# A change to a kernel

A Trainium2 kernel in raw Bass. Each change is traced through the code before it is run; then its result is given, and at the end why.

## The inputs

From the reference program:

~~~python
D_MODEL = 1024
BATCH = 1
SEQ = 128
DEPTH = 2
DEC_BATCH = 1
DEC_SEQ = 512
PAST_LEN = 128
GRID_W = 64
ATT_HEADS = 8
ATT_QK_DIM = 64
ATT_V_DIM = 2 * ATT_QK_DIM
ATT_QK_WIDTH = ATT_HEADS * 2 * ATT_QK_DIM
ATT_WIDTH = ATT_HEADS * ATT_V_DIM
ROPE_BASE = 10000.0
ROPE_AXIS_DIM = ATT_QK_DIM // 2
Q_BLOCK = 128
CONV_WIDTH = D_MODEL
CONV_K = 3
REC_HEADS = 8
REC_DK = 128
REC_DV = D_MODEL // REC_HEADS
REC_KW = REC_HEADS * REC_DK
REC_WIDTH = REC_HEADS * REC_DV
REC_CHUNK = 32
N_BRANCH = 3
PEER_HEADS = 8
PEER_N_KEYS = 128
PEER_N_EXPERTS = PEER_N_KEYS * PEER_N_KEYS
PEER_KEY_DIM = 256
PEER_HALF = PEER_KEY_DIM // 2
PEER_TOPK = 16
PEER_BLOCK = 128
LN_EPS = 1e-5
DEEPNORM_ALPHA = (2 * DEPTH) ** 0.25
DEEPNORM_BETA = (8 * DEPTH) ** -0.25
IN_SIZES = (ATT_QK_WIDTH, ATT_QK_WIDTH, ATT_WIDTH,
            CONV_WIDTH, CONV_WIDTH, CONV_WIDTH,
            REC_KW, REC_KW, REC_KW, REC_WIDTH, REC_WIDTH,
            N_BRANCH * D_MODEL)
W_IN_COLS = sum(IN_SIZES)
~~~

The reference program's inputs, by name, type and shape:

~~~text
x_prompt: float32 [1, 128, 1024]
x_sample: float32 [1, 512, 1024]
c: float32 [1, 1024]
cache_attn_k: float32 [1, 2, 128, 8, 128]
cache_attn_v: float32 [1, 2, 128, 8, 128]
state_hgrn: float32 [1, 2, 2, 8, 128, 128]
c_ctx: float32 [1024]
mod_w: float32 [2, 1024, 6144]
mod_b: float32 [2, 6144]
w_in: float32 [2, 1024, 14336]
attn_lambda: float32 [2, 4, 64]
attn_subln: float32 [2, 128]
conv_w: float32 [2, 3, 1024]
conv_b: float32 [2, 1024]
rec_lb: float32 [2, 2, 1024]
rec_norm: float32 [2, 128]
w_branch: float32 [2, 3, 1024, 1024]
w_out: float32 [2, 1024, 1024]
ln_g: float32 [2, 2, 1024]
ln_b: float32 [2, 2, 1024]
peer_wq: float32 [2, 1024, 2048]
peer_keys: float32 [2, 8, 2, 128, 128]
peer_u: float32 [2, 16384, 1024]
peer_v: float32 [2, 16384, 1024]
~~~

## The kernel

This version passes the check below. Parts that the changes do not touch are left out, as marked.

~~~python
import itertools
import math
from contextlib import ExitStack, contextmanager
import numpy as np
import concourse.bass as bass
from concourse import mybir
F32 = mybir.dt.float32
F32R = mybir.dt.float32r
U32 = mybir.dt.uint32
ALU = mybir.AluOpType
ACT = mybir.ActivationFunctionType
AX = mybir.AxisListType
P = 128
D = 1024
KT = D // P
DEPTH = 2
# ... lines 17 to 19 left out
NB = TOK // P
# ... lines 21 to 26 left out
EXPERTS = 128 * 128
PH = 8
TOPK = 16
EPS = 1e-5
ALPHA = (2 * DEPTH) ** 0.25
LOWEST = -3.0e38
# ... lines 33 to 38 left out
def fresh(name):
    return f"{name}_{next(COUNT)}"
class Steps:
    def __init__(self, eng, sem, base=0):
        self.eng, self.sem, self.base, self.n = eng, sem, base, 0
    def mark(self, ins):
        self.n += 1
        ins.then_inc(self.sem, 1)
        return self.base + self.n
    def __call__(self, ins):
        self.eng.wait_ge(self.sem, self.mark(ins))
# ... lines 50 to 63 left out
        self.engine, self.evac, self.after_on, self.after, self.after_all = engine, evac, after_on, after, after_all
# ... lines 65 to 67 left out
        self.rows, self.out_split, self.column, self.ident = rows, out_split, column, ident
# ... lines 69 to 95 left out
def projections(nc, name, jobs, ring, beside=None, then=None):
# ... lines 97 to 266 left out
def mod_bias(T, l, i, n=1):
    return T["mod_b"][l, i:i + n].rearrange("a i p n -> p (a i) n")
def mod_store(eng, T, l, i, pieces, stored, n=1):
    rows = T["mod_rows"][l, :, CHUNK * i:CHUNK * (i + n)].rearrange("a q (i g n) -> g (a q) i n", g=MOD_GROUPS, n=P)
# ... lines 271 to 280 left out
    high, low = h_split
    with ExitStack() as ctx:
        def sb(name, shape, dt=F32):
            return ctx.enter_context(nc.sbuf_tensor(fresh(name), shape, dt))
        lb_in, rows = sb("lb_in", [2, DEPTH, D]), sb("lb_out", [2, DEPTH, 2, D])
        top, total, sel = sb("lb_top", [2, 1, D]), sb("lb_total", [2, D]), sb("lb_sel", [2, DEPTH])
# ... lines 287 to 289 left out
        flat = [t[:].rearrange("p k t -> p (k t)") for t in (main, room[0], room[1])]
# ... lines 291 to 388 left out
def merge_jobs(nc, l, T, branch, h_split, branch_split, sig, merged_t, merged_split=None):
# ... lines 390 to 429 left out
        out_split = [ctx.enter_context(nc.sbuf_tensor(fresh(f"conv_out_{part}"), [P, KT, TOK], F32R)) for part in ("high", "low")]
# ... lines 431 to 471 left out
        def sb(name, shape):
            return ctx.enter_context(nc.sbuf_tensor(fresh(name), shape, F32))
        self.nc, self.T, self.one = nc, T, bass.ds(l, 1)
        self.cos, self.sin, self.turned = o_tok[:, 0, 0:LAT], o_tok[:, 0, LAT:2 * LAT], o_tok[:, 1, 0:LAT]
# ... lines 476 to 480 left out
        T, tables, lam = self.T, self.S[0], self.S[1]
# ... lines 482 to 499 left out
        V = self.nc.vector
# ... lines 501 to 509 left out
        def sb(name, shape):
            return ctx.enter_context(nc.sbuf_tensor(fresh(name), shape, F32))
# ... lines 512 to 534 left out
        def sb(name, shape):
            return ctx.enter_context(nc.sbuf_tensor(fresh(name), shape, F32))
# ... lines 537 to 541 left out
        ps_s = ctx.enter_context(nc.psum_tensor(fresh("att_ps_s"), [P, 2, 1024], F32))
# ... lines 543 to 547 left out
        def where(n):
            return n // BLOCKS, n % BLOCKS
# ... lines 550 to 611 left out
                def turn(n):
                    pe.wait_ge(mixed, n + 1)
                    if n:
                        pe.wait_ge(pt_ready, n)
                    for kb in range(width(n) // P):
                        last = nc.tensor.transpose(ps_t[:, kb * P:(kb + 1) * P], prob[n % 2][:, 0, kb * P:(kb + 1) * P], ident[:])
                    last.then_inc(transposed, 1)
# ... lines 619 to 703 left out
        def sb(n, shape):
            return ctx.enter_context(nc.sbuf_tensor(fresh(f"{name}_{n}"), shape, F32))
# ... lines 706 to 716 left out
        V, ms_done, root_done = self.nc.vector, self.S[1], self.S[2]
# ... lines 718 to 741 left out
        def sb(name, shape, dt=F32):
            return ctx.enter_context(nc.sbuf_tensor(fresh(f"scan{d}_{name}"), shape, dt))
# ... lines 744 to 750 left out
        self.nc, self.T, self.d, self.lb, self.rows, self.kk, self.head = nc, T, d, lb, rows, kk, head
# ... lines 752 to 754 left out
        T, d, head = self.T, self.d, self.head
# ... lines 756 to 825 left out
def recurrent_out(nc, l, T, h_split, o_tok, sig, merged_t, ring, ident):
    with ExitStack() as ctx:
        branch_split = [ctx.enter_context(nc.sbuf_tensor(fresh(f"rec_out_{part}"), [P, KT, TOK], F32R)) for part in ("high", "low")]
# ... lines 829 to 835 left out
        def times_gate(c):
            def after(step, m, half):
                for j in range(2):
                    h = 4 * c + 2 * half + j
                    at = slice(h * P, (h + 1) * P)
                    last = nc.vector.scalar_tensor_tensor(o_tok[:, m, at], o_tok[:, m, at], beside.rstd[:, m * HEADS + h:m * HEADS + h + 1],
# ... lines 842 to 847 left out
        turn = Turn(o_tok, branch_split, beside.column[:, 0:1], ident)
# ... lines 849 to 852 left out
        self.gate, self.gate_rows, self.turn = gate, gate_rows, turn
        self.residual, self.x_rows, self.products = residual, x_rows, products
# ... lines 855 to 882 left out
def attention_out(nc, l, T, h_split, o_tok, sig, merged_t, x_tok, norm, rows, ring, ident):
    with ExitStack() as ctx:
        branch_split = [ctx.enter_context(nc.sbuf_tensor(fresh(f"att_out_{part}"), [P, KT, TOK], F32R)) for part in ("high", "low")]
# ... lines 886 to 889 left out
        turn = Turn(o_tok, branch_split, beside.column[:, 0:1], ident)
# ... lines 891 to 923 left out
def scan(nc, l, T, d, q_t, i_tok, kk, o_tok, ring, ident, then, head):
# ... lines 925 to 928 left out
    SUB, COMPS = 32, 6
    CW = COMPS * SUB
    XW = LEVELS + 1
    LAST = LEVELS * P
    PAIRS, GP, BLOCK_PAIRS = UNITS // 2, G // 2, HEADS // 2
    OFF = 512
# ... lines 935 to 937 left out
    with ExitStack() as ctx:
        def sb(name, shape, dt=F32):
            return ctx.enter_context(nc.sbuf_tensor(fresh(f"scan{d}_{name}"), shape, dt))
# ... lines 941 to 943 left out
        sides = [r[:].rearrange("p k n -> p (k n)") for r in ring]
# ... lines 945 to 948 left out
        part, summed = sb("part", [P, 2 * CW]), sb("summed", [P, 2, SUB])
# ... lines 950 to 957 left out
        def where(n):
            return blocks[n // HEADS], n % HEADS
# ... lines 960 to 977 left out
        with stage(nc, "sc_in", "sc_gate", "sc_ln", "sc_high", "sc_low", "sc_span", "sc_exped", "sc_turned", "sc_kdec",
# ... lines 979 to 997 left out
            def _(pe):
                def turn(g):
                    x = turn_item(g)
                    ps = ps_d[x % 2]
                    if g:
                        pe.wait_ge(low_done, g)
                        pe.wait_ge(rest_ready, g)
                    if x >= 2:
                        pe.wait_ge(exped, x - 1)
                    for m, lfp in enumerate((lf_high, lf_low)):
                        nc.tensor.matmul(ps[:, 0:W], suffix[:], lfp[g % 2][:], start=m == 0, stop=m == 1)
                    for h in range(G):
                        last = nc.tensor.transpose(ps[:, 512 + h * P:512 + (h + 1) * P], cols(group(kk, g), h), ident[:])
                    last.then_inc(spans, 1)
# ... lines 1012 to 1026 left out
                def pairs(q):
# ... lines 1028 to 1031 left out
                    for j in range(2):
# ... lines 1033 to 1037 left out
                        def far(t, width, a, s):
                            at = OFF + j * P + t * SUB
# ... lines 1040 to 1105 left out
            def _(act):
# ... lines 1107 to 1120 left out
                def side(g, first, last):
# ... lines 1122 to 1154 left out
            def _(dve):
                step = Steps(dve, dve_steps)
                V = nc.vector
                def low(g):
                    dve.wait_ge(high_done, g)
                    low_part(nc, lf_low[g % 2][:], lf[:], lf_high[g % 2][:]).then_inc(low_done, 1)
# ... lines 1161 to 1165 left out
                def side_of(q):
                    at = q % GP * 2 * XW * P
# ... lines 1168 to 1174 left out
                def assemble(q):
# ... lines 1176 to 1179 left out
                    full = [P, 2, P // SUB, SUB]
# ... lines 1181 to 1184 left out
                def carry(q):
                    b, at = heads(q)
# ... lines 1187 to 1198 left out
                    for j in range(2):
                        mine = state[:, at.start + j * P:at.start + (j + 1) * P]
                        last = V.scalar_tensor_tensor(mine, mine, decay[:, q % 4 * 2 + j:q % 4 * 2 + j + 1], s[:, j * P:(j + 1) * P], ALU.mult, ALU.add)
# ... lines 1202 to 1208 left out
                for q in range(PAIRS):
# ... lines 1210 to 1214 left out
                    if q % GP == 0 and g + 2 < GROUPS:
                        low(g + 2)
                    assemble(q)
# ... lines 1218 to 1230 stand in the diff
            piece = small[i][:, used[i]:used[i] + size]
            used[i] += size
            return piece if len(shape) == 1 else piece.rearrange("p (a n) -> p a n", a=shape[0])
# ... lines 1234 to 1237 left out
        diag = [carve(1, P) for _ in range(DIAGS)]
        lists, cand = carve(1, 2, P), carve(1, TOPK * TOPK)
        hit = carve(1, 2, TOPK * TOPK).rearrange("p a (i j) -> p a i j", i=TOPK)
        w_high, w_low = ([sb(f"ex_{n}{j}", [P, KT, HALF], F32R) for j in range(2)] for n in ("wh", "wl"))
        index = [sb(f"ex_index{j}", [P, TOPK], U32) for j in range(4)]
        centred = [sb(f"ex_centred{j}", [P, TOPK]) for j in range(4)]
        dot = [sb(f"ex_dot{j}", [P, TOPK]) for j in range(2)]
# ... lines 1245 to 1250 stand in the diff
        best, pos = sb("ex_best", [P, TOPK]), sb("ex_pos", [P, TOPK], U32)
        part_u, part_f = sb("ex_partu", [P, 2, TOPK], U32), sb("ex_partf", [P, 2, TOPK])
        num = sb("ex_num", [P, 2, TOPK])
        iota, base = sb("ex_iota", [P, TOPK]), sb("ex_base", [P, DEPTH])
# ... lines 1255 to 1260 left out
        goes_on = w_next is not None
        FIRST, POOL_BLOCKS = (PH - 1) * NB, (2, 3)
        ps_y = [ctx.enter_context(nc.psum_tensor(fresh(f"ex_ps_y{j}"), [P, D], F32)) for j in range(2)]
        ps_q = ctx.enter_context(nc.psum_tensor(fresh("ex_ps_q"), [P, 2, 2 * P], F32))
        ps_s = ctx.enter_context(nc.psum_tensor(fresh("ex_ps_s"), [P, 512], F32))
        ps_h = ctx.enter_context(nc.psum_tensor(fresh("ex_ps_h"), [P, D], F32))
        LEAD = 3
        def where(n):
            return n // NB, n % NB
        def query_job(n):
# ... lines 1271 to 1282 stand in the diff
            new_psum = [ps_h, ps_y[(units - 2) % 2]]
            @block.sync
            def _(sp):
                def weights(h):
                    sp.wait_ge(low_done, h)
                    sp.dma_start(raw, query_weights(T, l, h)).then_inc(raw_in, 16)
                sp.dma_start(iota[:], T["iota"]).then_inc(loaded, 16)
                sp.dma_start(base[:], T["base"]).then_inc(loaded, 16)
# ... lines 1291 to 1301 left out
                def residual_in(b):
# ... lines 1303 to 1305 left out
                    sp.dma_start(x_tok[:, b, :], middle(b)).then_inc(x_in, 16)
                for b in range(3):
                    residual_in(b)
                sp.wait_ge(scored, units)
                sp.dma_start(g_first, T["ln_g"][bass.ds(l, 1), 0, :].to_broadcast([P, D])).then_inc(first_gb, 16)
                sp.wait_ge(routed, units)
                sp.dma_start(b_first, T["ln_b"][bass.ds(l, 1), 0, :].to_broadcast([P, D])).then_inc(first_gb, 16)
                for j, row in enumerate(("ln_g", "ln_b")):
                    sp.dma_start(gb[:, j, :], T[row][bass.ds(l, 1), 1, :].to_broadcast([P, D])).then_inc(gb_in, 16)
# ... lines 1315 to 1323 stand in the diff
                for b in range(NB):
                    sp.wait_ge(x_done, b + 1)
                    sp.dma_start(x_to(b), x_tok[:, b, :]).then_inc(stored, 16)
# ... lines 1327 to 1352 stand in the diff
                for b in POOL_BLOCKS if goes_on else ():
                    x, h = x_tok[:, b, :], h_new[:, b, :]
                    pool.wait_ge(x_done, b + 1)
                    tail(nc.gpsimd.tensor_tensor(h, x, vec[:, 0, 1, :], ALU.mult))
                    nc.gpsimd.tensor_tensor(h, h, vec[:, 0, 0, :], ALU.add).then_inc(h_by_pool, 1)
# ... lines 1358 to 1403 stand in the diff
                head = Steps(dve, head_steps)
                def centre(b):
                    V.tensor_scalar(n_tok[:, b, :], r_tok[:, b, :], mv[:, b, 0:1], root[:, b:b + 1], ALU.subtract, ALU.mult).then_inc(n_done, 1)
# ... lines 1407 to 1411 left out
                def head_low_of(b):
                    cols = slice(b * P, (b + 1) * P)
                    dve.wait_ge(h_high, b + 1)
                    low_part(nc, h_split[1][:, :, cols], head_psum[b % 2][:].rearrange("p (k t) -> p k t", k=KT), h_split[0][:, :, cols]).then_inc(h_low, 1)
                def gather_sum(n):
                    h, b = where(n)
                    dve.wait_ge(v_used, TOPK * (n + 1))
                    if n == 0:
                        dve.wait_ge(kept, 16 * NB)
                    if h == 0:
                        V.tensor_copy(y_tok[:, b, :], ps_y[n % 2][:]).then_inc(y_out, 1)
                    else:
                        V.tensor_tensor(y_tok[:, b, :], y_tok[:, b, :], ps_y[n % 2][:], ALU.add).then_inc(y_out, 1)
# ... lines 1425 to 1432 left out
                def residual(b):
                    x, y = x_tok[:, b, :], y_tok[:, b, :]
                    if b == 0:
                        dve.wait_ge(gate_in, 32)
                    dve.wait_ge(y_out, FIRST + b + 1)
                    tail(V.tensor_tensor(y, y, gate[:, b // (NB - 1), :], ALU.mult))
                    tail(V.scalar_tensor_tensor(x, x, ALPHA, y, ALU.mult, ALU.add))
                    for half in range(2):
                        tail(V.bn_stats(stats[:, b, 6 * half:6 * half + 6], x_tok[:, b, half * 512:(half + 1) * 512]))
                    tail(V.bn_aggr(mv[:, b, :], stats[:, b, :]))
                    V.tensor_scalar(mv[:, b, 1:2], mv[:, b, 1:2], EPS, None, ALU.add).then_inc(var_done, 1)
                def inverse(part, b0, b1):
                    dve.wait_ge(root_done, part + 1)
                    tail(V.reciprocal(root[:, b0:b1], root[:, b0:b1]))
                def normal_rows(b):
                    x = x_tok[:, b, :]
                    if b == 0:
                        dve.wait_ge(gb_in, 32)
                    tail(V.scalar_tensor_tensor(x, x, mv[:, b, 0:1], gb[:, 0, :], ALU.subtract, ALU.mult))
                    V.scalar_tensor_tensor(x, x, root[:, b:b + 1], gb[:, 1, :], ALU.mult, ALU.add).then_inc(x_done, 1)
                def modulated(b):
# ... lines 1454 to 1457 left out
                def behind_dot(n, s):
                    if n == units - 2:
                        if s in (5, 7):
                            again((s - 5) // 2)
                        if s in (9, 12):
                            residual(s // 3 - 3)
                    if n == units - 1:
                        if s == 1:
# ... lines 1466 to 1479 stand in the diff
                    dve.wait_ge(new_high, b + 1)
                    low_part(nc, h_split[1][:, :, cols], new_psum[b % 2][:].rearrange("p (k t) -> p k t", k=KT), h_split[0][:, :, cols]).then_inc(new_low, 1)
                dve.wait_ge(head_root, 1)
# ... lines 1483 to 1489 left out
                head_low_of(1)
                centre(3)
                centre(4)
# ... lines 1493 to 1547 stand in the diff
                def high(h):
                    if h:
                        act.wait_ge(raw_in, 16 * h)
                    if h >= 2:
                        act.wait_ge(asked, 3 * (h - 1))
                    act.activation(w_high[h % 2][:], raw if h else raw_first, ACT.Copy).then_inc(high_done, 1)
                def turn(n):
                    job = query_job(n)
                    b = where(n)[1]
                    width = 2 * P if b < NB - 1 else P
                    act.wait_ge(asked, job + 1)
                    if n == 0:
                        act.wait_ge(n_done, NB)
                    if n >= 5:
                        act.wait_ge(scored, n - 3 if b < NB - 1 else n - 2)
                    act.activation(q_t[job % 2][:, :, 0:width], ps_q[:, :, 0:width], ACT.Copy).then_inc(turned, 1)
                def rows_of(n):
# ... lines 1565 to 1570 stand in the diff
                                   ACT.Copy).then_inc(h_high, 1)
                def roots(blocks, b0, b1):
                    act.wait_ge(var_done, blocks)
                    act.activation(root[:, b0:b1], mv[:, b0:b1, 1], ACT.Sqrt).then_inc(root_done, 1)
# ... lines 1575 to 1579 left out
                turn(0)
                head_high_of(2)
                head_high_of(3)
# ... lines 1583 to 1634 stand in the diff
                    pe.wait_ge(turned, job + 1)
                    if n:
                        pe.wait_ge(listed, n)
                    toks = slice(b % 2 * P, (b % 2 + 1) * P) if b < NB - 1 else slice(0, P)
                    for a in range(2):
# ... lines 1640 to 1649 stand in the diff
                    if b >= 2:
                        pe.wait_ge(h_low, b - 1)
                    for k in range(KT):
                        last = nc.tensor.transpose(head_psum[b % 2][:, k * P:(k + 1) * P], h_tok[:, b, k * P:(k + 1) * P], ident[:])
                    last.then_inc(h_turned, 1)
                def new_turn(b):
                    if b in POOL_BLOCKS:
                        pe.wait_ge(h_by_pool, POOL_BLOCKS.index(b) + 1)
# ... lines 1658 to 1664 stand in the diff
                        pe.wait_ge(new_low, b - 1)
                    for k in range(KT):
# ... lines 1667 to 1681 left out
                pe.wait_ge(h_low, 5)
                for n in range(units):
# ... lines 1684 to 1697 stand in the diff
    return lambda b: x_rows[b * P:(b + 1) * P, :]
def trunk(nc, T, depth=DEPTH, stop=None):
    with ExitStack() as ctx:
        def sb(name, shape, dt=F32):
            return ctx.enter_context(nc.sbuf_tensor(fresh(name), shape, dt))
        ident = sb("ident", [P, P])
        main = sb("main", [P, KT, TOK])
        rooms = [sb(f"room{i}", [P, KT, PAD]) for i in range(2)]
        h_split = [sb(f"h_{part}", [P, KT, TOK], F32R) for part in ("high", "low")]
        ring = [sb(f"ring{i}", [P, KT, CHUNK]) for i in range(2)]
        norm = sb("norm_stats", [P, NB, 12]), sb("norm_mv", [P, NB, 2])
        def flat(t):
            return t[:].rearrange("p k t -> p (k t)")[:, 0:KT * TOK]
        def by_token(t):
            return flat(t).rearrange("p (b n) -> p b n", b=NB)
# ... lines 1713 to 1720 stand in the diff
        begin(nc, T, h_split, ident, ring, main, rooms)
        for l in range(depth):
# ... lines 1723 to 1725 left out
            attention(nc, l, T, h_split, by_token(rooms[0]), by_token(rooms[1]), ring, ident)
            attention_out(nc, l, T, h_split, by_token(rooms[0]), by_channel(rooms[1]), main, by_token(rooms[1]), norm, rows, ring, ident)
# ... lines 1728 to 1734 stand in the diff
    levels = np.zeros((2, P, LEVELS + 1, P), np.float32)
    mask = np.zeros((2, P, LEVELS + 1, P), np.float32)
# ... lines 1737 to 1747 left out
    for p in range(P):
        at = p // 32 * 32
# ... lines 1750 to 1756 left out
    for c in range(P):
        axis, place = (c % QK) // half, c % half
# ... lines 1759 to 1769 left out
def layouts(a):
# ... lines 1771 to 1780 left out
    return {
# ... lines 1782 to 1785 left out
        "mod_w": chunks(a["mod_w"])[[*range(DEPTH), 0]], "mod_b": mod_b[[*range(DEPTH), 0]], "w_in": w_in_chunks, "w_first": w_in_chunks[[*range(DEPTH), 0], RQ], "lam": a["attn_lambda"],
        "subln": a["attn_subln"], "conv": conv.reshape(DEPTH, 4, KT, P).transpose(0, 3, 2, 1), "rec_lb": a["rec_lb"],
# ... lines 1788 to 1794 stand in the diff
SCRATCH = {"x_rows": (TOK, D), "mod_rows": (DEPTH + 1, 2, 6 * D), "mod_silu": (P, KT, 32), "lb_rows": (2, DEPTH, 2, D)}
def build(nc, arrays, depth=DEPTH, stop=None):
# ... lines 1797 to 1814 left out
~~~

## The check

Each version is built for the chip and then run in the instruction-level simulator with its race detector on. The run must end, and the outputs must be finite and agree with the reference within bounds. A version can fail by a data race, a semaphore race, a deadlock, NaN or inf, wrong values, a read of memory that it has not written, or a refusal by the build. The simulator fills memory that was never written with NaN and refuses most reads of bytes that still belong to an earlier tile.

## Change 1, to the kernel above

~~~diff
--- before.py
+++ after.py
@@ -1218,13 +1218,14 @@
                     if q:
                         carry(q - 1)
                 carry(PAIRS - 1)
-def experts(nc, l, T, h_split, h_tok, y_tok, r_tok, norm, early, small, ident, u_in, v_in, ring, middle, x_to, w_next):
+def experts(nc, l, T, h_split, h_tok, y_tok, r_tok, norm, early, small, ident, uv_in, ring, middle, x_to, w_next):
     units = NB * PH
     with ExitStack() as ctx:
         def sb(name, shape, dt=F32):
             return ctx.enter_context(nc.sbuf_tensor(fresh(name), shape, dt))
-        U_SLOTS = V_SLOTS = DIAGS = 8
-        u_row, v_row = ([room[:].rearrange("p k n -> p (k n)")[:, s * D:(s + 1) * D] for room in rooms for s in range(4)] for rooms in (ring, early))
+        SLOTS = DIAGS = 8
+        pair_row = [room[:].rearrange("p k n -> p (k n)")[:, s * 2 * D:(s + 1) * 2 * D] for room in (*ring, *early) for s in range(2)]
+        u_row, v_row = ([row[:, side * D:(side + 1) * D] for row in pair_row] for side in range(2))
         used = [0, 0]
         def carve(i, *shape):
             size = math.prod(shape)
@@ -1245,6 +1246,7 @@
         act_v = [sb(f"ex_act{j}", [P, TOPK]) for j in range(2)]
         soft = [sb(f"ex_soft{j}", [P, TOPK]) for j in range(2)]
         total = [sb(f"ex_total{j}", [P, 1]) for j in range(2)]
+        share = [sb(f"ex_share{j}", [P, TOPK]) for j in range(2)]
         wgt = [sb(f"ex_w{j}", [P, TOPK]) for j in range(2)]
         top, top_i = sb("ex_top", [P, 2, TOPK]), sb("ex_topi", [P, 2, TOPK], U32)
         top_f = sb("ex_topf", [P, 2, TOPK])
@@ -1271,12 +1273,12 @@
             h, b = where(n)
             return 3 * h + b // 2
         with stage(nc, "ex_in", "ex_wraw", "ex_high", "ex_low", "ex_asked", "ex_turned", "ex_scored", "ex_udone", "ex_vdone", "ex_gelu",
-                   "ex_wgt", "ex_diagd", "ex_yout", "ex_going", "ex_dve", "ex_routed", "ex_recip", "ex_picking", "ex_listed", "ex_rows",
+                   "ex_wgt", "ex_diagd", "ex_yout", "ex_going", "ex_dve", "ex_routed", "ex_recip", "ex_share", "ex_softd", "ex_centred", "ex_picking", "ex_listed", "ex_rows",
                    "ex_xin", "ex_gatein", "ex_gbin", "ex_vecin", "ex_tail", "ex_var", "ex_root", "ex_xdone", "ex_hdone", "ex_tp", "ex_nhigh",
                    "ex_nlow", "ex_stored", "ex_hroot", "ex_head", "ex_n", "ex_h", "ex_htp", "ex_hhigh", "ex_hlow",
                    "ex_kept", "ex_gfirst", "ex_hpool", "ex_ptail") as (block, sems):
-            (loaded, raw_in, high_done, low_done, asked, turned, scored, u_used, v_used, gelu_done,
-             w_ready, diag_ready, y_out, going, dve_steps, routed, recip_done, picking, listed, rows_ready,
+            (loaded, raw_in, high_done, low_done, asked, turned, scored, dotted, v_used, gelu_done,
+             weighed, diag_ready, y_out, going, dve_steps, routed, recip_done, share_ready, soft_done, centred_done, picking, listed, rows_ready,
              x_in, gate_in, gb_in, vec_in, tail_steps, var_done, root_done, x_done, h_done, transposed, new_high, new_low, stored,
              head_root, head_steps, n_done, n_scaled, h_turned, h_high, h_low, kept, first_gb, h_by_pool, pool_tail) = sems
             head_psum = ps_y
@@ -1315,9 +1317,9 @@
                 for b in range(3, NB):
                     residual_in(b)
                 if goes_on:
-                    sp.wait_ge(u_used, TOPK * units - U_SLOTS // 2)
+                    sp.wait_ge(v_used, TOPK * units - SLOTS + 2)
                     sp.dma_start(ring[0][:], w_next).then_inc(stored, 16)
-                    sp.wait_ge(u_used, TOPK * units)
+                    sp.wait_ge(v_used, TOPK * units - SLOTS + 4)
                     for cond in range(2):
                         for j in range(2):
                             sp.dma_start(vec[:, cond, j, :], mod_row(T, l + 1, cond, j)).then_inc(vec_in, 16)
@@ -1327,26 +1329,14 @@
                 sp.wait_ge(stored, 16 * (NB + goes_on))
             @block.gpsimd
             def _(pool):
-                def gather(rows, arrived, table, n, s):
-                    slot = s % len(rows)
-                    nc.gpsimd.indirect_dma_start(rows[slot], None, table, bass.IndirectOffsetOnAxis(
-                        ap=index[n % 4][:, s:s + 1], axis=0)).then_inc(arrived[slot], 16)
-                for n in range(units + 1):
-                    if n < units:
-                        pool.wait_ge(routed, n + 1)
-                    for s in range(0, TOPK, 2):
-                        if n < units:
-                            if TOPK * n + s >= U_SLOTS:
-                                pool.wait_ge(u_used, TOPK * n + s + 2 - U_SLOTS)
-                            pool.sem_inc(going, 1)
-                            for j in (s, s + 1):
-                                gather(u_row, u_in, T["peer_u"], n, j)
-                        if n:
-                            if TOPK * (n - 1) + s >= V_SLOTS:
-                                pool.wait_ge(v_used, TOPK * (n - 1) + s + 2 - V_SLOTS)
-                            pool.sem_inc(going, 1)
-                            for j in (s, s + 1):
-                                gather(v_row, v_in, T["peer_v"], n - 1, j)
+                for n in range(units):
+                    pool.wait_ge(routed, n + 1)
+                    for s in range(TOPK):
+                        if TOPK * n + s >= SLOTS:
+                            pool.wait_ge(v_used, TOPK * n + s + 1 - SLOTS)
+                        pool.sem_inc(going, 1)
+                        nc.gpsimd.indirect_dma_start(pair_row[s % SLOTS], None, T["peer_uv"], bass.IndirectOffsetOnAxis(
+                            ap=index[n % 4][:, s:s + 1], axis=0)).then_inc(uv_in[s % SLOTS], 16)
                 tail = Steps(pool, pool_tail)
                 if goes_on:
                     pool.wait_ge(h_done, 1)
@@ -1358,46 +1348,92 @@
             @block.vector
             def _(dve):
                 V = nc.vector
-                def choose(n):
-                    step = Steps(dve, dve_steps, n * CHOICE_STEPS)
-                    dve.wait_ge(scored, n + 1)
-                    V.tensor_copy(lists[:], ps_s[:, 0:2 * P].rearrange("p (a n) -> p a n", a=2)).then_inc(listed, 1)
-                    dve.wait_ge(listed, n + 1)
-                    for lo in (0, 8):
+                def choose(n, part):
+                    def chosen(step, ins):
+                        ins.then_inc(dve_steps, 1)
+                        assert step <= CHOICE_STEPS
+                    def behind(step):
+                        dve.wait_ge(dve_steps, n * CHOICE_STEPS + step)
+                    full = [P, 2, TOPK, TOPK]
+                    lo = 0 if part < 4 else 8
+                    if part == 0:
+                        dve.wait_ge(scored, n + 1)
+                        V.tensor_copy(lists[:], ps_s[:, 0:2 * P].rearrange("p (a n) -> p a n", a=2)).then_inc(listed, 1)
+                    if part == 1:
+                        dve.wait_ge(listed, n + 1)
+                    if part == 3:
+                        behind(2)
+                    if part in (1, 3):
+                        dve.sem_inc(picking, 1)
+                        lo = 0 if part == 1 else 8
+                        for a in range(2):
+                            last = V.max(top[:, a, lo:lo + 8], lists[:, a, :])
+                        chosen(1 if part == 1 else 3, last)
+                    if part == 2:
+                        behind(1)
                         dve.sem_inc(picking, 1)
                         for a in range(2):
-                            last = V.max(top[:, a, lo:lo + 8], lists[:, a, :])
-                        step(last)
+                            V.max_index(top_i[:, a, 0:8], top[:, a, 0:8], lists[:, a, :])
+                            last = V.match_replace(lists[:, a, :], top[:, a, 0:8], lists[:, a, :], LOWEST)
+                        chosen(2, last)
+                    if part == 4:
+                        behind(3)
                         dve.sem_inc(picking, 1)
                         for a in range(2):
-                            last = V.max_index(top_i[:, a, lo:lo + 8], top[:, a, lo:lo + 8], lists[:, a, :])
-                            if lo == 0:
-                                last = V.match_replace(lists[:, a, :], top[:, a, 0:8], lists[:, a, :], LOWEST)
-                        step(last)
-                    V.tensor_copy(top_f[:], top_i[:])
-                    step(V.tensor_tensor(cand[:].rearrange("p (i j) -> p i j", i=TOPK), top[:, 0, :].unsqueeze(2).to_broadcast([P, TOPK, TOPK]),
-                                         top[:, 1, :].unsqueeze(1).to_broadcast([P, TOPK, TOPK]), ALU.add))
-                    dve.sem_inc(picking, 1)
-                    step(V.max(best[:, 0:8], cand[:]))
-                    dve.sem_inc(picking, 1)
-                    V.max_index(pos[:, 0:8], best[:, 0:8], cand[:])
-                    step(V.match_replace(cand[:], best[:, 0:8], cand[:], LOWEST))
-                    dve.sem_inc(picking, 1)
-                    step(V.max(best[:, 8:16], cand[:]))
-                    dve.sem_inc(picking, 1)
-                    step(V.max_index(pos[:, 8:16], best[:, 8:16], cand[:]))
-                    V.tensor_scalar(centred[n % 4][:], best[:], best[:, 0:1], None, ALU.subtract)
-                    V.tensor_scalar(part_u[:, 0], pos[:], 4, None, ALU.logical_shift_right)
-                    step(V.tensor_scalar(part_u[:, 1], pos[:], 15, None, ALU.bitwise_and))
-                    step(V.tensor_copy(part_f[:], part_u[:]))
-                    full = [P, 2, TOPK, TOPK]
-                    step(V.tensor_tensor(hit[:], part_f[:].unsqueeze(3).to_broadcast(full),
-                                         iota[:].unsqueeze(1).unsqueeze(1).to_broadcast(full), ALU.is_equal))
-                    step(V.tensor_tensor(hit[:], hit[:], top_f[:].unsqueeze(2).to_broadcast(full), ALU.mult))
-                    step(V.tensor_reduce(num[:], hit[:], AX.X, ALU.add))
-                    step(V.scalar_tensor_tensor(num[:, 0], num[:, 0], float(P), num[:, 1], ALU.mult, ALU.add))
-                    V.tensor_scalar(index[n % 4][:], num[:, 0], base[:, bass.ds(l, 1)], None, ALU.add).then_inc(routed, 1)
-                    assert step.n == CHOICE_STEPS, step.n
+                            last = V.max_index(top_i[:, a, 8:16], top[:, a, 8:16], lists[:, a, :])
+                        chosen(4, last)
+                    if part == 5:
+                        behind(4)
+                        V.tensor_copy(top_f[:], top_i[:])
+                        chosen(5, V.tensor_tensor(cand[:].rearrange("p (i j) -> p i j", i=TOPK), top[:, 0, :].unsqueeze(2).to_broadcast([P, TOPK, TOPK]),
+                                                  top[:, 1, :].unsqueeze(1).to_broadcast([P, TOPK, TOPK]), ALU.add))
+                    if part == 6:
+                        behind(5)
+                        dve.sem_inc(picking, 1)
+                        chosen(6, V.max(best[:, 0:8], cand[:]))
+                    if part == 7:
+                        behind(6)
+                        dve.sem_inc(picking, 1)
+                        V.max_index(pos[:, 0:8], best[:, 0:8], cand[:])
+                        chosen(7, V.match_replace(cand[:], best[:, 0:8], cand[:], LOWEST))
+                    if part == 8:
+                        behind(7)
+                        dve.sem_inc(picking, 1)
+                        chosen(8, V.max(best[:, 8:16], cand[:]))
+                    if part == 9:
+                        behind(8)
+                        dve.sem_inc(picking, 1)
+                        chosen(9, V.max_index(pos[:, 8:16], best[:, 8:16], cand[:]))
+                        V.tensor_scalar(centred[n % 4][:], best[:], best[:, 0:1], None, ALU.subtract).then_inc(centred_done, 1)
+                    if part == 10:
+                        behind(9)
+                        V.tensor_scalar(part_u[:, 0], pos[:], 4, None, ALU.logical_shift_right)
+                        chosen(10, V.tensor_scalar(part_u[:, 1], pos[:], 15, None, ALU.bitwise_and))
+                    if part == 11:
+                        behind(10)
+                        chosen(11, V.tensor_copy(part_f[:], part_u[:]))
+                    if part == 12:
+                        behind(11)
+                        chosen(12, V.tensor_tensor(hit[:], part_f[:].unsqueeze(3).to_broadcast(full),
+                                                   iota[:].unsqueeze(1).unsqueeze(1).to_broadcast(full), ALU.is_equal))
+                    if part == 13:
+                        behind(12)
+                        chosen(13, V.tensor_tensor(hit[:], hit[:], top_f[:].unsqueeze(2).to_broadcast(full), ALU.mult))
+                    if part == 14:
+                        behind(13)
+                        chosen(14, V.tensor_reduce(num[:], hit[:], AX.X, ALU.add))
+                    if part == 15:
+                        behind(14)
+                        chosen(15, V.scalar_tensor_tensor(num[:, 0], num[:, 0], float(P), num[:, 1], ALU.mult, ALU.add))
+                        behind(15)
+                        V.tensor_scalar(index[n % 4][:], num[:, 0], base[:, bass.ds(l, 1)], None, ALU.add).then_inc(routed, 1)
+                def shares(n):
+                    dve.wait_ge(soft_done, n + 1)
+                    if n >= 2:
+                        dve.wait_ge(weighed, TOPK * (n - 1))
+                    V.reciprocal(total[n % 2][:], total[n % 2][:]).then_inc(recip_done, 1)
+                    dve.wait_ge(recip_done, n + 1)
+                    V.tensor_scalar(share[n % 2][:], soft[n % 2][:], total[n % 2][:], None, ALU.mult).then_inc(share_ready, 1)
                 def low(h):
                     dve.wait_ge(high_done, h + 1)
                     low_part(nc, w_low[h % 2][:], raw if h else raw_first, w_high[h % 2][:]).then_inc(low_done, 1)
@@ -1466,14 +1502,18 @@
                             again(2)
                         if s == 3:
                             residual(2)
+                        if s == 4:
+                            gather_sum(units - 2)
                         if s == 8:
                             again(3)
+                        if s == 10:
+                            residual(3)
                         if s == 12:
                             again(4)
-                        if s == 13:
-                            inverse(0, 0, 3)
+                        if s == 14:
+                            inverse(0, 0, 4)
                             normal_rows(0)
-                        if s == 14:
+                        if s == 15:
                             normal_rows(1)
                 def new_low_of(b):
                     cols = slice(b * P, (b + 1) * P)
@@ -1493,55 +1533,56 @@
                 for b in range(2, NB):
                     scaled(b)
                 dve.wait_ge(loaded, 48)
-                choose(0)
+                for part in range(TOPK):
+                    choose(0, part)
                 head_low_of(2)
                 head_low_of(3)
-                choose(1)
+                for part in range(TOPK):
+                    choose(1, part)
                 for n in range(units):
                     h, b = where(n)
                     dve.wait_ge(rows_ready, n + 1)
                     for s in range(TOPK):
-                        row = u_row[s % U_SLOTS]
-                        dve.wait_ge(u_in[s % U_SLOTS], (l * units + n) * 32 + 16 * (s // U_SLOTS + 1))
+                        row = u_row[s % SLOTS]
+                        dve.wait_ge(uv_in[s % SLOTS], (l * units + n) * 32 + 16 * (s // SLOTS + 1))
                         V.tensor_tensor_reduce(out=row, in0=row, in1=ps_h[:], scale=1.0, scalar=0.0, op0=ALU.mult,
-                                               op1=ALU.add, accum_out=dot[n % 2][:, s:s + 1]).then_inc(u_used, 1)
+                                               op1=ALU.add, accum_out=dot[n % 2][:, s:s + 1]).then_inc(dotted, 1)
+                        if n == 0 and s == 1:
+                            head_low_of(4)
+                            shares(0)
+                        if n + 2 < units:
+                            if s == 1:
+                                choose(n + 2, 0)
+                            if s:
+                                choose(n + 2, s)
+                        if s == 7 and n + 1 < units:
+                            shares(n + 1)
+                        if n == 0 and s == 9:
+                            low(1)
+                        if s == 11 and b == NB - 1 and h + 2 < PH:
+                            low(h + 2)
                         behind_dot(n, s)
-                    dve.wait_ge(gelu_done, n + 1)
-                    V.reciprocal(total[n % 2][:], total[n % 2][:]).then_inc(recip_done, 1)
-                    dve.wait_ge(recip_done, n + 1)
-                    V.scalar_tensor_tensor(wgt[n % 2][:], act_v[n % 2][:], total[n % 2][:], soft[n % 2][:], ALU.mult, ALU.mult).then_inc(w_ready, 1)
-                    if n == 0:
-                        head_low_of(4)
-                        low(1)
-                    if n + 2 < units:
-                        choose(n + 2)
                     if n and n < units - 1:
                         gather_sum(n - 1)
-                    if b == NB - 1 and h + 2 < PH:
-                        low(h + 2)
                 def onward(step, b):
                     if goes_on:
                         step(b)
                 normal_rows(2)
+                normal_rows(3)
                 if goes_on:
-                    dve.wait_ge(u_used, TOPK * units)
                     dve.wait_ge(vec_in, 64)
                     tail(V.tensor_scalar(vec[:, :, 1, :], vec[:, :, 1, :], 1.0, None, ALU.add))
                 onward(modulated, 0)
                 onward(modulated, 1)
-                gather_sum(units - 2)
-                residual(3)
+                gather_sum(units - 1)
+                residual(4)
                 onward(new_low_of, 0)
                 onward(new_low_of, 1)
-                inverse(1, 3, 4)
-                normal_rows(3)
-                gather_sum(units - 1)
-                residual(4)
+                inverse(1, 4, 5)
+                normal_rows(4)
+                onward(modulated, 4)
                 onward(new_low_of, 2)
                 onward(new_low_of, 3)
-                inverse(2, 4, 5)
-                normal_rows(4)
-                onward(modulated, 4)
                 onward(new_low_of, 4)
             @block.scalar
             def _(act):
@@ -1565,6 +1606,11 @@
                     if n < NB:
                         act.wait_ge(n_scaled, n + 1)
                     act.activation(ps_h[:], h_tok[:, where(n)[1], :], ACT.Copy).then_inc(rows_ready, 1)
+                def soften(n):
+                    act.wait_ge(centred_done, n + 1)
+                    if n >= 2:
+                        act.wait_ge(share_ready, n - 1)
+                    act.activation(soft[n % 2][:], centred[n % 4][:], ACT.Exp, accum_out=total[n % 2][:]).then_inc(soft_done, 1)
                 def head_high_of(b):
                     act.wait_ge(h_turned, b + 1)
                     act.activation(h_split[0][:, :, b * P:(b + 1) * P], head_psum[b % 2][:].rearrange("p (k t) -> p k t", k=KT),
@@ -1583,52 +1629,55 @@
                 turn(2)
                 head_high_of(4)
                 high(1)
+                soften(0)
                 for n in range(units):
                     h, b = where(n)
-                    act.wait_ge(routed, n + 1)
-                    act.activation(soft[n % 2][:], centred[n % 4][:], ACT.Exp, accum_out=total[n % 2][:])
-                    if n == units - 1:
-                        roots(3, 0, 3)
-                    act.wait_ge(u_used, TOPK * (n + 1))
-                    act.activation(act_v[n % 2][:], dot[n % 2][:], ACT.Gelu).then_inc(gelu_done, 1)
                     if n + 1 < units:
-                        rows_of(n + 1)
-                    act.wait_ge(w_ready, n + 1)
+                        soften(n + 1)
                     for s in range(TOPK):
-                        if TOPK * n + s >= DIAGS:
-                            act.wait_ge(v_used, TOPK * n + s + 1 - DIAGS)
-                        act.activation(diag[s % DIAGS], ident[:], ACT.Copy, scale=wgt[n % 2][:, s:s + 1]).then_inc(diag_ready, 1)
-                        if s == TOPK // 2 - 2:
-                            if n and n + LEAD < units and where(n + LEAD)[1] % 2 == 0:
-                                turn(n + LEAD)
-                        if s == TOPK // 2:
-                            if b == 2 and h + 2 < PH:
-                                high(h + 2)
+                        r, at = TOPK * n + s, slice(s, s + 1)
+                        act.wait_ge(dotted, r + 1)
+                        if s == TOPK - 1 and n + 1 < units:
+                            rows_of(n + 1)
+                        act.activation(act_v[n % 2][:, at], dot[n % 2][:, at], ACT.Gelu).then_inc(gelu_done, 1)
+                        if s == 0:
+                            act.wait_ge(share_ready, n + 1)
+                        act.wait_ge(gelu_done, r + 1)
+                        act.activation(wgt[n % 2][:, at], act_v[n % 2][:, at], ACT.Copy, scale=share[n % 2][:, at]).then_inc(weighed, 1)
+                        act.wait_ge(weighed, r + 1)
+                        if r >= DIAGS:
+                            act.wait_ge(v_used, r + 1 - DIAGS)
+                        act.activation(diag[s % DIAGS], ident[:], ACT.Copy, scale=wgt[n % 2][:, at]).then_inc(diag_ready, 1)
+                        if s == 9 and n and n + LEAD < units and where(n + LEAD)[1] % 2 == 0:
+                            turn(n + LEAD)
+                        if s == 10 and b == 2 and h + 2 < PH:
+                            high(h + 2)
+                        if s == 12 and n == units - 1:
+                            roots(4, 0, 4)
                 for b in range(NB):
                     if b == 2:
-                        roots(4, 3, 4)
+                        roots(5, 4, 5)
                     if goes_on:
                         act.wait_ge(transposed, b + 1)
                         act.activation(h_split[0][:, :, b * P:(b + 1) * P], new_psum[b % 2][:].rearrange("p (k t) -> p k t", k=KT),
                                        ACT.Copy).then_inc(new_high, 1)
-                    if b == 2:
-                        roots(5, 4, 5)
             @block.tensor
             def _(pe):
-                def ask(n):
+                def ask(n, sides=(0, 1)):
                     h, b = where(n)
                     width = 2 * P if b < NB - 1 else P
                     job = query_job(n)
                     pe.wait_ge(low_done, h + 1)
                     if job:
                         pe.wait_ge(turned, job)
-                    for a in range(2):
+                    for a in sides:
                         w_cols, toks = slice(a * P, (a + 1) * P), slice(b * P, b * P + width)
                         for k in range(KT):
                             for m, (w, x) in enumerate(((w_high, 0), (w_high, 1), (w_low, 0))):
                                 last = nc.tensor.matmul(ps_q[:, a, 0:width], w[h % 2][:, k, w_cols], h_split[x][:, k, toks],
                                                         start=k == 0 and m == 0, stop=k == KT - 1 and m == 2)
-                    last.then_inc(asked, 1)
+                    if 1 in sides:
+                        last.then_inc(asked, 1)
                 def score(n):
                     h, b = where(n)
                     job = query_job(n)
@@ -1640,10 +1689,10 @@
                         last = nc.tensor.matmul(ps_s[:, a * P:(a + 1) * P], q_t[job % 2][:, a, toks], keys[:, 2 * h + a, :], start=True, stop=True)
                     last.then_inc(scored, 1)
                 def sums(n, s):
-                    pe.wait_ge(v_in[s % V_SLOTS], (l * units + n) * 32 + 16 * (s // V_SLOTS + 1))
+                    pe.wait_ge(uv_in[s % SLOTS], (l * units + n) * 32 + 16 * (s // SLOTS + 1))
                     pe.wait_ge(diag_ready, TOPK * n + s + 1)
                     for c in (0, 512):
-                        last = nc.tensor.matmul(ps_y[n % 2][:, c:c + 512], diag[s % DIAGS], v_row[s % V_SLOTS][:, c:c + 512], start=s == 0, stop=s == TOPK - 1)
+                        last = nc.tensor.matmul(ps_y[n % 2][:, c:c + 512], diag[s % DIAGS], v_row[s % SLOTS][:, c:c + 512], start=s == 0, stop=s == TOPK - 1)
                     last.then_inc(v_used, 1)
                 def head_turn(b):
                     pe.wait_ge(n_scaled, b + 1)
@@ -1658,7 +1707,7 @@
                     else:
                         pe.wait_ge(h_done, b + 1 if b < 2 else 3)
                     if b == 0:
-                        pe.wait_ge(u_used, TOPK * units)
+                        pe.wait_ge(dotted, TOPK * units)
                     elif b == 1:
                         pe.wait_ge(y_out, units - 1)
                     else:
@@ -1684,14 +1733,12 @@
                     if n >= 2:
                         pe.wait_ge(y_out, n - 1)
                     for s in range(TOPK):
-                        if s == 2 and n and n + LEAD < units and where(n + LEAD)[1] % 2 == 0:
-                            ask(n + LEAD)
-                        if s == TOPK - 4 and n + LEAD < units:
+                        if s in (2, 5) and n and n + LEAD < units and where(n + LEAD)[1] % 2 == 0:
+                            ask(n + LEAD, (0,) if s == 2 else (1,))
+                        if s == TOPK - 3 and n + LEAD < units:
                             score(n + LEAD)
                         sums(n, s)
-                        if goes_on and n == units - 1 and s in (8, 11):
-                            new_turn((s - 8) // 3)
-                for b in range(2, NB) if goes_on else ():
+                for b in range(NB) if goes_on else ():
                     new_turn(b)
 CHOICE_STEPS = 15
 def token_rows(x_rows):
@@ -1713,8 +1760,7 @@
         def by_channel(t):
             return flat(t).rearrange("p (k t) -> p k t", k=KT)
         y_tok = by_token(main)
-        u_in = [ctx.enter_context(nc.semaphore(fresh(f"u_in{s}"))) for s in range(TOPK // 2)]
-        v_in = [ctx.enter_context(nc.semaphore(fresh(f"v_in{s}"))) for s in range(TOPK // 2)]
+        uv_in = [ctx.enter_context(nc.semaphore(fresh(f"uv_in{s}"))) for s in range(TOPK // 2)]
         middle = token_rows(T["x_rows"])
         def rows(b):
             return T["y_sample"][b * P:(b + 1) * P, :] if b < NB - 1 else T["y_prompt"]
@@ -1728,7 +1774,7 @@
             with ExitStack() as peer:
                 early = [peer.enter_context(nc.sbuf_tensor(fresh(f"early{i}"), [P, KT, CHUNK], F32)) for i in range(2)]
                 small = peer.enter_context(nc.sbuf_tensor(fresh("peer_small"), [P, 2 * D], F32))
-                experts(nc, l, T, h_split, by_token(rooms[0]), y_tok, by_token(rooms[1]), norm, early, (flat(rooms[1]), small), ident, u_in, v_in, ring, middle, rows,
+                experts(nc, l, T, h_split, by_token(rooms[0]), y_tok, by_token(rooms[1]), norm, early, (flat(rooms[1]), small), ident, uv_in, ring, middle, rows,
                         T["w_first"][bass.ds(l + 1, 1)].rearrange("a p k n -> (a p) k n") if l + 1 < depth else None)
 def constants():
     eye = np.eye(P, dtype=np.float32)
@@ -1788,7 +1834,7 @@
         "rec_norm": a["rec_norm"], "w_branch": chunks(a["w_branch"]), "w_out": chunks(a["w_out"]), "ln_g": a["ln_g"],
         "ln_b": a["ln_b"], "peer_wq": chunks(a["peer_wq"]),
         "peer_keys": a["peer_keys"].reshape(DEPTH, 2 * PH, P, P).transpose(0, 3, 1, 2),
-        "peer_u": a["peer_u"].reshape(DEPTH * EXPERTS, D), "peer_v": a["peer_v"].reshape(DEPTH * EXPERTS, D),
+        "peer_uv": np.concatenate([a["peer_u"], a["peer_v"]], axis=-1).reshape(DEPTH * EXPERTS, 2 * D),
     }
 OUTPUTS = {"y_prompt": (CTX, D), "y_sample": (LAT, D), "new_k": (DEPTH, CTX, D), "new_v": (DEPTH, CTX, D),
            "new_state": (DEPTH, 2, P, D)}
~~~

### Trace

1. Hunks in order.
- `experts` signature: `uv_in` replaces `u_in, v_in`. `pair_row` makes eight slots of 2·D floats over `ring` and `early`; `u_row`/`v_row` are their halves.
- New tile `share`, two of [P, 16].
- Stage semaphores: `share_ready`, `soft_done`, `centred_done` added; `u_used` becomes `dotted`, `w_ready` becomes `weighed`.
- SP: the waits before `w_next` and `vec` now use `v_used`.
- Pool: one gather per expert from `peer_uv`.
- DVE: `choose` cut into 16 parts spread over the dots; `shares` added; tail work reordered.
- ACT: `soften`; Gelu, weight and diagonal made per expert.
- PE: `ask` split by side, `score` moved to s=13, `new_turn` all after the loop.
- Trunk and layouts: eight semaphores, one joined table.

2. Does each name meet its semaphore? The first string line gives 10 names, to `gelu_done`. The second gives 13, `ex_wgt` to `ex_rows`, against `weighed` to `rows_ready`, also 13, in the same order. The lines below did not change. Eight semaphores leave the trunk and three enter the stage.

3. Are the slots in bounds? The old code took four D-wide rows from each room, 4096 floats; the new takes two of 2048. Slots 0,1 are ring[0], 2,3 ring[1], 4..7 early. The table is `DEPTH * EXPERTS` = 32768 rows of 2048 floats, u then v, so a gathered row fits its slot and the halves match. `share` adds 128 bytes of data per partition.

4. Can a gather overwrite a live row? Row r waits `v_used >= r + 1 - 8`. For r=8 that is 1, so row 0 was summed. PE counts row 0 only after `diag_ready` 1, which follows `weighed` 1, `gelu_done` 1 and `dotted` 1. The in-place write of the u half and the read of the v half are therefore both ordered before the refill. Last trip, r=639: wait 632, so row 631 is finished.

5. Can `uv_in` be met by a wrong increment? Each slot gets two gathers per unit, 32 counts. Unit n, s=9 awaits (l·40+n)·32+32 on slot 1. The next gather into that slot needs `v_used` for this row, hence both waits have passed. One DMA is in flight per slot, which meets the Trainium skill's DMA page: one semaphore per in-flight slot, and only the full 16 means landed.

6. Does `choose` keep its order? At s=1 it runs parts 0 and 1, then part s each time to 15. Marks 1..15 occur once each, so `n * CHOICE_STEPS + step` matches. Same-engine reads after writes: part 3 waits 2 (replaced `lists`), part 4 waits 3, part 5 waits 4, parts 6 to 8 follow, part 9 waits 8 so `best` is whole for `centred`, part 10 waits 9, and part 15 waits 14 and then 15 before `index`. The VectorE page warns that its drain does not protect such reads; each has a wait. `top_f` from part 5 precedes mark 5 on the FIFO, long before part 13.

7. Are the rotating choice buffers free? `choose(n+2)` writes `index[(n+2)%4]`, last used by gathers of unit n-2; DVE awaited all of them as `uv_in`. `centred` of that slot was read by `soften(n-2)`, which `soft_done` has covered through `shares`. `ps_s`: `score(n+3)` waits `listed >= n+3`, given by `choose(n+2, 0)`.

8. Are softmax values ready and not overwritten? `soften(0)` waits `centred_done` 1, from `choose(0)`. `shares(0)` at unit 0, s=1 waits `soft_done` 1. `soften(n+1)` for n≥1 waits `share_ready >= n`, meaning `shares(n-1)` has read the same `soft`/`total` pair. `shares(n+1)` waits `weighed >= 16n`, meaning unit n-1 has finished with that `share`. For n=10 that is 160, units 0..9. Both `recip_done` and `share_ready` rise once per unit.

9. Could startup deadlock? PE waits `h_low` 5 before its loop, and `head_low_of(4)` now comes after two dots. Those need `routed` 1, `rows_ready` 1 and two gathers; rows 0..7 need no `v_used`. DVE then does `head_low_of(4)`, `shares(0)` and only then `choose(2, 0)` awaiting `scored` 3. ACT has `turn(2)`, `head_high_of(4)`, `high(1)`, `soften(0)` before its loop, and none needs a sum. Part of PE's lead-in is left out, but `head_low_of(4)` precedes the `scored` 3 wait on either placement of `score(2)`.

10. Middle trip, n=10 (h=2, b=0). The DVE wait of `choose(12, 0)` is `scored` 13, from PE unit 9, s=13. That score awaits `turned`; any new turn sits at ACT s=9, which awaits `asked` from PE s=5. PE reaches s=5 with diagonals 0..4, issued before ACT s=9. `shares(11)` at s=7 waits `soft_done` 12, at the start of ACT unit 10; ACT leaves unit 9 needing `v_used` 152, sums PE can make. PE needs `y_out` 9, the end of DVE unit 9. No cycle.

11. Does splitting `ask` harm the shared `ps_q` bank? The two sides occupy 2·256·4 = 2048 bytes, one bank. The PSUM page warns that a second `first_mm` clears the first group's bits, but side 0 has stopped before side 1 starts, and the data remain. ACT reads only after `asked`; the intervening sums use `ps_y`. `q_t` reuse: at unit 2 `ask(5)` follows `score(4)` on PE, so `asked` for it implies units 2 and 3 were scored.

12. Are per-expert ACT operations ordered? `act_v` column waits `gelu_done >= r+1`, `wgt` column waits `weighed >= r+1`, `dot` column waits `dotted >= r+1`. DVE writing another column of `dot` touches other bytes. Rewriting a column two units later follows `v_used`, hence ACT's reads. `rows_of(n+1)` at s=15 follows `dotted` 16(n+1), so `ps_h` is idle when ACT rewrites it.

13. Weight preparation: `high(h+2)` at ACT b=2, s=10 awaits asks of head h, the last at unit 5h+1. `low(h+2)` is at DVE b=4; head h+2 is asked at unit 5h+7. `low(1)` at unit 0 precedes its ask at unit 2. This closes.

14. Last unit. `gather_sum(38)` at s=4 awaits `v_used` 624, PE unit 38 complete. `residual(3)` at s=10 awaits `y_out` 39, just supplied, after `again(3)` at s=8. ACT `roots(4, 0, 4)` after s=12 awaits `var_done` 4; DVE reaches s=10 with sums through row 626, whose diagonals ACT already made. DVE s=14 awaits `root_done` 1. Part 1 then awaits 2 from `roots(5, 4, 5)`, after `residual(4)`.

15. SP reuse: 640-8+2=634 means s=0..9 summed, so slots 0,1 in ring[0] are empty for `w_next`. 636 means s=10,11 too, so ring[1] is empty. The declaration of `vec` is left out; the old wait on dots alone and the 4·D size agree with ring[1], but this is not printed.

16. Tail: PE `new_turn(0)` waits `dotted` 640 and h_done; `new_turn(1)` waits `y_out` 39, releasing `ps_y[0]`. DVE supplies low parts 0,1 before `normal_rows(4)`, and ACT places the last root before block 2's high copy, after `var_done` 5. Pool can make blocks 2,3 from `x_done` 3,4. Then low 2,3,4 follow. No cyclic wait. `x_done` still rises in block order.

17. Nothing printed fails. The riskiest access is the early refill of a slot whose u half DVE writes and v half PE reads; `pool.wait_ge(v_used, TOPK * n + s + 1 - SLOTS)` closes it through the ACT chain. Residual doubt lies in left-out aliases, such as `vec` and `h_new`, and in hidden uses of renamed values. The forecast is a pass.

Verdict before the run: it passes the check (chance of passing: 83 in 100).

### Result

The version passed the check. It also gave the right result on a Trainium2 chip.

## Why change 1 passed

A near version deadlocked:

~~~text
DeadlockException: Deadlock detected!
simulate(): machine quiescent with 14 timeline(s) still parked — deadlock:
  Core 0: PE waits for DVE, DVE waits for SP, SP waits for PE.
  Core 0: PE is stuck at I-33575 (EventSemaphore, just before kernel.py:1717): ex_hdone_453 (Sem211) is 0 and must be >= 1. DVE I-24694 (TensorTensor, kernel.py:1493) would add 1, but comes 3 instructions after I-24689, where DVE is stuck; 2 more instructions would add to it.
  Core 0: DVE is stuck at I-24689 (TensorSc
~~~

From that version to this one (the hunks that bear on the fault; 4 others are left out):

~~~diff
--- before.py
+++ after.py
@@ -1740,7 +1739,5 @@
                             score(n + LEAD)
                         sums(n, s)
-                        if goes_on and n == units - 1 and s in (8, 11):
-                            new_turn((s - 8) // 3)
-                for b in range(2, NB) if goes_on else ():
+                for b in range(NB) if goes_on else ():
                     new_turn(b)
 CHOICE_STEPS = 15
~~~

The easiest place to break was the last unit, n=39. PE's `new_turn(0)` needs `h_done`, which `modulated(0)` gives only after `dve.wait_ge(vec_in, 64)`. SP loads `vec` only after `sp.wait_ge(v_used, TOPK * units - SLOTS + 2)` (634) and the second wait, 636. So PE has to issue sums s=9 and s=11 before it waits for `h_done`. This version ensures that: `for b in range(NB) if goes_on else ():` places every `new_turn` after the sixteenth sum.

The near version called `new_turn` at `s in (8, 11)`. After `sums(39, 8)`, `v_used` is at most 624+9=633, one short of 634. The message gives the same ring: PE waits for DVE with `ex_hdone_453` at 0, DVE for SP, SP for PE. The stuck DVE instruction is cut off at `TensorSc`; likely it is the `vec` add. DVE could get that far, because row 639 is gathered at `v_used` 632.

The early calls also stood in the kernel before the change. There SP waited on `u_used`, which DVE's dots alone advance, so nothing came back to PE's sums of the last unit. Sharing slots moved SP's waits to `v_used`. The rule comes from the code: PE's queue cannot pass a wait whose answer needs its own later sums.

The trace in hindsight. Step 1's PE line names what decided it: `new_turn` all after the loop. Step 16's "No cyclic wait" is right, but the step did not write out the link from `h_done` through `vec_in` to `v_used` 636 and PE's own sums, although step 15 had recounted 634 and 636. The real risk was therefore only half closed.

Step 15 rested on the unprinted declaration of `vec`, and step 9 on PE's partly unprinted lead-in. The result leaves no failure from those, nor from the `h_new` alias in step 17.

To carry over. When merged buffers move a load's wait from one engine's counter to another's, follow that load's consumers back to the engine which now advances the counter. Check that this engine issues the increments before it waits on those consumers.
